# A change to a kernel

A Trainium2 kernel in Tile. Each change is traced through the code before it is run; then its result is given, and at the end why.

## The inputs

From the reference program:

~~~python
D_MODEL = 1024
BATCH = 1
SEQ = 1024
DEPTH = 2
DEC_BATCH = 1
DEC_SEQ = 32
PAST_LEN = 256
CHUNK = 64
N_A = DEPTH // 2
N_B = DEPTH - N_A
POOL_WINDOWS = (2, 4, 8, 16)
POOL_GROUP = D_MODEL // 8
POOL_WIDTH = 4 * POOL_GROUP
POOL_HIST = max(POOL_WINDOWS) - 1
N_DIFF_HEADS = 4
DIFF_HEAD_DIM = D_MODEL // 16
DIFF_V_DIM = 2 * DIFF_HEAD_DIM
DIFF_Q_WIDTH = N_DIFF_HEADS * 2 * DIFF_HEAD_DIM
DIFF_OUT_WIDTH = N_DIFF_HEADS * DIFF_V_DIM
N_MEM = 256
N_MEM_HEADS = 4
MEM_HEAD_DIM = D_MODEL // 8
MEM_WIDTH = N_MEM_HEADS * MEM_HEAD_DIM
MIX_IN = POOL_WIDTH + MEM_WIDTH
MIX_OUT = POOL_WIDTH + MEM_WIDTH
D_FF = 4 * D_MODEL
Q_BLOCK = 128
EPS = 1e-6
kernel_name = "yoco_pool_diffattn_streaming_step"
_drawn_inputs = setup_inputs
def setup_inputs(seed: int = 0) -> dict:
    key = jax.random.key(seed)
    ks = iter(jax.random.split(key, 32))
    f32 = jnp.float32
    nrm = lambda shape, s=1.0: jax.random.normal(next(ks), shape, f32) * s
    gain = lambda shape: 1.0 + 0.05 * jax.random.normal(next(ks), shape, f32)
    return {
        "x_prompt": nrm((BATCH, SEQ, D_MODEL)),
        "x_sample": nrm((DEC_BATCH, DEC_SEQ, D_MODEL)),
        "mem_prompt": nrm((BATCH, N_MEM, D_MODEL)),
        "cache_k": nrm((DEC_BATCH, PAST_LEN, N_DIFF_HEADS, DIFF_V_DIM)),
        "cache_v": nrm((DEC_BATCH, PAST_LEN, N_DIFF_HEADS, DIFF_V_DIM)),
        "cache_mem_k": nrm((DEPTH, DEC_BATCH, N_MEM, N_MEM_HEADS, MEM_HEAD_DIM)),
        "cache_mem_v": nrm((DEPTH, DEC_BATCH, N_MEM, N_MEM_HEADS, MEM_HEAD_DIM)),
        "state_pool": nrm((N_A, DEC_BATCH, POOL_HIST, POOL_WIDTH)),
        "g_attn": gain((DEPTH, D_MODEL)),
        "w_in": nrm((DEPTH, D_MODEL, MIX_IN), D_MODEL ** -0.5),
        "w_out": nrm((DEPTH, MIX_OUT, D_MODEL), MIX_OUT ** -0.5),
        "g_mem": gain((DEPTH, D_MODEL)),
        "w_mem_kv": nrm((DEPTH, D_MODEL, 2 * MEM_WIDTH), D_MODEL ** -0.5),
        "g_ffn": gain((DEPTH, D_MODEL)),
        "w_ff1": nrm((DEPTH, D_MODEL, D_FF), D_MODEL ** -0.5),
        "w_ff2": nrm((DEPTH, D_FF, D_MODEL), D_FF ** -0.5),
        "w_pool": nrm((N_A, 4, POOL_GROUP, POOL_GROUP), POOL_GROUP ** -0.5),
        "pool_scale": gain((N_A, POOL_WIDTH)),
        "lambda_qk": nrm((N_B, 4, DIFF_HEAD_DIM), 0.1),
        "g_subln": gain((N_B, DIFF_V_DIM)),
        "g_kv": gain((D_MODEL,)),
        "w_kv": nrm((D_MODEL, 2 * N_DIFF_HEADS * DIFF_V_DIM), D_MODEL ** -0.5),
        "g_final": gain((D_MODEL,)),
    }
def setup_inputs(seed=0):
    import zlib
    import numpy as np
    out = dict(_drawn_inputs(seed))
    spreads = {}
    factors = {'g_subln': 4.257}
    for name, (base, spread) in spreads.items():
        noise = np.random.default_rng([zlib.crc32(name.encode()), seed]).standard_normal(out[name].shape)
        drawn = base * np.exp(spread * noise) if base else spread * noise
        out[name] = __import__('jax').numpy.asarray(drawn.astype(out[name].dtype))
    for name, factor in factors.items():
        out[name] = (out[name] * factor).astype(out[name].dtype)
    return out
~~~

## The kernel

This version passes the check below. Parts that the changes do not touch are left out, as marked.

~~~python
import math
from contextlib import ExitStack
import numpy as np
import concourse.bass as bass
import concourse.tile as tile
from concourse import mybir
F32 = mybir.dt.float32
F32R = mybir.dt.float32r
AF = mybir.ActivationFunctionType
ALU = mybir.AluOpType
AX = mybir.AxisListType
D = 1024
SEQ = 1024
NS = 32
NT = SEQ + NS
GW = 352
NG = 3
C = 8
# ... lines 19 to 26 left out
NRAW = 6
# ... lines 28 to 34 left out
class Kern:
    def __init__(self, ctx, tc, t):
        self.ctx, self.tc, self.nc, self.t = ctx, tc, tc.nc, t
    def mm3(self, ps, ah, al, bh, bl, first, last, more=False):
        mm = self.nc.tensor.matmul
        mm(ps, lhsT=ah, rhs=bh, start=first, stop=False, skip_group_check=more)
        mm(ps, lhsT=ah, rhs=bl, start=False, stop=False, skip_group_check=more)
        self.last_mm = mm(ps, lhsT=al, rhs=bh, start=False, stop=last, skip_group_check=more)
    def split(self, hi, lo, src, lo_eng=None):
        self.nc.scalar.copy(hi, src)
        (lo_eng or self.nc.vector).tensor_tensor(lo, src, hi.bitcast(F32), ALU.subtract)
# ... lines 46 to 70 left out
    def raw_tile(self, src):
        raw = self.wpool.tile([128, 4, 128], F32, tag="wraw", name="wraw", bufs=NRAW)
        self.nc.sync.dma_start(raw.rearrange("p a b -> p (a b)"), src)
        return raw
    def weight_load(self):
# ... lines 76 to 78 left out
        if w is None:
            self.wstop = True
        else:
            self.wraw.append(([self.raw_tile(w[0][:, 512 * a:512 * a + 512]) for a in range(2)],) + w[1:])
    def part(self, src, eng):
# ... lines 84 to 86 left out
        self.nc.scalar.copy(hi, src)
        eng.tensor_tensor(lo, src, hi.bitcast(F32), ALU.subtract)
        return hi, lo
    def weight_split(self):
        nc = self.nc
        if not self.wraw:
            self.weight_load()
        if not self.wraw:
            return
        raws, gcol, eng = self.wraw.pop(0)
        if gcol is not None:
            for a, raw in enumerate(raws):
                g = self.gains[:, gcol + 4 * a:gcol + 4 * a + 4].unsqueeze(2).broadcast_to([128, 4, 128])
                nc.gpsimd.tensor_tensor(raw, raw, g, ALU.mult)
        self.wready.append([self.part(raw, eng) for raw in raws])
    def weight(self):
        while len(self.wready) < 1 + self.ahead:
            n = len(self.wready)
            self.weight_split()
            if len(self.wready) == n:
                break
        return self.wready.pop(0)
    def dense(self, ps, W, g, turn=False):
        steps = self.g_dense(ps, W, g)
        with self.tc.issue_after(self.last_mm.ins) if turn else ExitStack():
            next(steps)
        for _ in steps:
            pass
    def g_dense(self, ps, W, g, chunks=range(C)):
        for c in chunks:
            hi, lo = W[c // 4]
            self.mm3(ps, hi[:, c % 4, :], lo[:, c % 4, :], self.xh[g][:, c, :], self.xl[g][:, c, :],
                     c == 0, c == C - 1)
            yield 0.45
        if chunks[-1] == C - 1:
            self.tick()
    def stile(self):
# ... lines 124 to 132 stand in the diff
        return self.psum.tile([128, 512], F32, tag="dn", name="dn", bufs=2)
    def sctile(self):
        return self.psum.tile([128, 1024], F32, tag="sc", name="sc", bufs=2)
    def alloc_x(self, g):
        h = self.xpool.tile([128, C, GW], F32R, tag=f"xh{g}", name=f"xh{g}")
        l = self.xpool.tile([128, C, GW], F32R, tag=f"xl{g}", name=f"xl{g}")
        self.xh[g], self.xl[g] = h, l
    def after(self, tiles, fn):
        self.pend.append([tiles, fn])
    def tick(self):
        due = [x for x in self.pend if x[0] <= 1]
        self.pend = [[n - 1, fn] for n, fn in self.pend if n > 1]
        for _, fn in due:
            fn()
    def sumsq_add(self, acc, x, first, pool, N=GW, tag="sq", eng=None):
# ... lines 148 to 153 left out
        (eng or nc.vector).tensor_tensor(acc, acc, sq, ALU.add)
    def rstd(self, acc, n, r, pool=None, tile=None, out=False):
        nc = self.nc
        N = r.shape[-1]
        ps = (tile or self.stile)()[:, :N]
        acc = acc if isinstance(acc, list) else [acc]
        for i, part in enumerate(acc):
            nc.tensor.matmul(ps, lhsT=self.ones, rhs=part, start=i == 0, stop=i == len(acc) - 1)
        y = (pool or self.base).tile([128, N], F32, tag="rs_y", name="rs_y", bufs=1)
        nc.scalar.activation(y, ps, AF.Ln, bias=self.epsc, scale=1.0 / n)
        nc.scalar.activation(y, y, AF.Exp, scale=-0.5)
        nc.scalar.activation(r, y, AF.Square)
        nc.vector.scalar_tensor_tensor(r, ps, n * EPS, r, ALU.add, ALU.mult)
        nc.vector.tensor_scalar(r, r, -0.5 / n, 1.5, ALU.mult, ALU.add)
# ... lines 168 to 172 left out
    def take(self, x, g, c, gcol=None, pool=(1, 3, 5)):
        h, lo = self.xh[g][:, c, :], self.xl[g][:, c, :]
        if gcol is None:
            self.split(h, lo, x, self.nc.gpsimd if c in pool else self.nc.vector)
            return
        gain = self.gains[:, gcol + c:gcol + c + 1]
        self.nc.scalar.mul(h, x, gain)
        self.nc.vector.scalar_tensor_tensor(lo, x, gain, h.bitcast(F32), ALU.mult, ALU.subtract)
    def setup(self):
        nc, t, ctx, tc = self.nc, self.t, self.ctx, self.tc
        self.done = set()
        self.pu, self.pend, self.last_exp, self.last_add = {}, [], None, None
        self.wlist, self.wraw, self.wready, self.ahead, self.wstop = self.weights(), [], [], 1, False
        self.base = ctx.enter_context(tc.tile_pool(name="base", bufs=1))
        self.dram = ctx.enter_context(tc.tile_pool(name="dram", bufs=1, space=bass.MemoryType.DRAM))
        self.wpool = ctx.enter_context(tc.tile_pool(name="wpool", bufs=1))
        self.wdest = self.wpool, NW
        self.xpool = ctx.enter_context(tc.tile_pool(name="xpool", bufs=1))
        self.xh, self.xl, self.rs = [None] * NG, [None] * NG, [None] * NG
# ... lines 192 to 199 left out
        self.oscr = [[self.dram.tile([128, NT], F32, name=f"oscr{l}{c}") for c in range(8)] for l in range(2)]
        self.xscr = [self.dram.tile([128, C, GW], F32, name=f"xscr{g}") for g in range(NG)]
    def setup_late(self, b):
# ... lines 203 to 206 left out
        self.claim(b, (("os", 512, 2),))
        nc.sync.dma_start(self.dists, t["dists"])
        for i in range(0, 1152, 384):
            dt = b.tile([128, 384], F32, tag="os", name="dt", bufs=2)
# ... lines 211 to 214 left out
        lq = b.tile([128, 388], F32, tag="os", name="lq", bufs=2)
# ... lines 216 to 220 left out
        nc.vector.tensor_reduce(sm, pr, AX.X, ALU.add)
# ... lines 222 to 224 left out
        nc.vector.tensor_scalar(self.lam, ex[:, 0:1], ex[:, 1:2], LAM_INIT, ALU.subtract, ALU.add)
        self.gsub = b.tile([128, 1], F32, name="gsub")
        nc.vector.tensor_scalar(self.gsub, self.gains[:, GSUB:GSUB + 1], 1.0 - LAM_INIT, None, ALU.mult)
    def mem_load(self, p):
        self.mx = p.tile([128, C, 256], F32, name="memx", tag="memx")
        self.nc.sync.dma_start(self.mx, self.t["mem"])
    def mem_rstd(self, p):
        self.mr = p.tile([128, 256], F32, tag="mr", name="mr")
        acc = p.tile([128, 256], F32, tag="mks", name="macc", bufs=2)
        for c in range(C):
            self.sumsq_add(acc, self.mx[:, c, :], c == 0, p, 256, "mvs", self.nc.gpsimd)
        self.rstd(acc, D, self.mr)
    def mem_gain(self, l, p):
        for _ in self.mem_gains(l, p):
            pass
    def mem_gains(self, l, p):
        nc = self.nc
        self.mh = p.tile([128, C, 256], F32R, tag="mh", name="mh")
        self.ml = p.tile([128, C, 256], F32R, tag="ml", name="ml")
        for c in range(C):
# ... lines 245 to 253 left out
    def mem_kv(self, l, j, p):
        nc, t = self.nc, self.t
        W = self.weight()
        ps = self.dntile()[:, :256]
        for c in range(C):
            hi, lo = W[c // 4]
            self.mm3(ps, hi[:, c % 4, :], lo[:, c % 4, :], self.mh[:, c, :], self.ml[:, c, :], c == 0, c == C - 1)
# ... lines 261 to 269 left out
    def mem_v(self, l, j, s, p):
        nc, t = self.nc, self.t
        pt = self.dntile()[:, :256]
# ... lines 273 to 275 left out
        nc.scalar.copy(s2.rearrange("p a b -> p (a b)"), pt)
        nc.sync.dma_start(t["mem_v"][l, j - 4], s2)
        nc.sync.dma_start(self.vscr[l][j - 4], s2)
    def mem_project(self, l, h, p, out, qs, gate=()):
        nc = self.nc
        W = self.weight()
        for key in gate:
            yield from self.until(key)
        q = [self.qp.tile([128, 2, 512], F32R, tag="q", name="mq", bufs=self.nq) for a in range(2)]
        for g in range(NG):
            ps = self.dntile()[:, :GW]
            yield from self.g_dense(ps, W, g)
            qf = p.tile([128, GW], F32, tag="qf", name="qf", bufs=2)
            nc.vector.tensor_tensor(qf, ps, self.rs[g], ALU.mult)
            for a, lo, hi in ((0, 0, 512), (1, 512, SEQ)):
                lo, hi = max(lo, g * GW), min(hi, (g + 1) * GW)
                if lo < hi:
                    s = slice(lo - 512 * a, hi - 512 * a)
                    self.split(q[a][:, 0, s], q[a][:, 1, s], qf[:, lo - g * GW:hi - g * GW], nc.gpsimd)
            if g == NG - 1:
                nc.gpsimd.tensor_copy(qs[:, h, :], qf[:, GW - NS:])
        out[h] = q
    def mem_load_kv(self, l, h, p):
# ... lines 299 to 303 left out
        self.split(k[:, 0], k[:, 1], kr)
        vr = p.tile([128, 2, 128], F32, tag="mkr", name="mvr", bufs=1)
        nc.sync.dma_start(vr, self.vscr[l][h])
        self.split(v[:, 0], v[:, 1], vr)
        return k, v
    def mem_scores(self, p, kv, q, key):
        nc = self.nc
        k = kv[0]
        sc = self.sctile()
        for i in range(4):
            qc = slice(128 * i, 128 * i + 128)
# ... lines 315 to 322 left out
        self.done.add(key)
        yield 0.33
    def mem_values(self, l, h, half, p, kv, pr):
        nc = self.nc
        v = kv[1]
        parts = []
        for a in range(2):
            pt = self.mmtile()
            for i in range(4):
                b = 256 * i + 128 * a
                nc.tensor.transpose(pt[:, 128 * i:128 * i + 128], pr[:, b:b + 128], self.ident)
            ph = p.tile([128, 512], F32R, tag="aTh", name="aTh", bufs=2)
            pl = p.tile([128, 512], F32R, tag="aTl", name="aTl", bufs=2)
            self.split(ph, pl, pt)
            parts.append((ph, pl))
            yield 0.6
        po = self.mmtile()
# ... lines 340 to 348 stand in the diff
        vc = self.qp.tile([128, 4, 2, 128], F32, tag="q", name="mvc", bufs=self.nq)
        nc.scalar.dma_start(kc, t["cmk"][l])
# ... lines 351 to 356 stand in the diff
        nc.gpsimd.tensor_scalar(pr, pr, rs[:, 0:1], 1.0, ALU.mult, ALU.mult)
        yield from self.wait(4)
        pt = self.mmtile()[:, :256]
        for a in range(2):
            nc.tensor.transpose(pt[:, 128 * a:128 * a + 128], pr[:, 128 * a:128 * a + 128], self.ident)
        aT = p.tile([128, 256], F32, tag="aTh", name="msT", bufs=2)
        nc.scalar.copy(aT, pt)
        yield from self.wait(2)
        po = self.mmtile()[:, :128]
        for h in range(4):
            for a in range(2):
                b = 128 * a + NS * h
                nc.tensor.matmul(po[:, NS * h:NS * h + NS], lhsT=vc[:, h, a, :], rhs=aT[:, b:b + NS],
# ... lines 370 to 377 stand in the diff
            self.need(fill, qq, h)
            with self.tc.issue_after(self.last_exp.ins) if self.last_exp else ExitStack():
# ... lines 380 to 385 stand in the diff
                yield from self.mem_scores(p, kv, qq[h][half], ("m", l, h, half))
                self.later(3, self.mem_values(l, h, half, p, kv, self.mem_pr))
    def until(self, key):
        while key not in self.done:
            yield None
    def wait(self, w):
        while w > 0:
            yield 1.0
            w -= 1.0
    def drive(self, units, fill, ratio):
        self.queue, self.side, self.round = [], [], 0
        for unit in units:
            while self.step(unit, fill, ratio):
                pass
        idle = iter(())
        while self.queue or self.side:
            self.step(idle, fill, ratio)
    def step(self, unit, fill, ratio):
        w = next(unit, None)
        alive = w is not None
        owed = w or 0.0
        while self.queue and self.queue[0][0] <= self.round:
            t = next(self.queue[0][1], None)
            if t is None:
# ... lines 410 to 413 left out
        for x in list(self.side):
            t = next(x, None)
            if t is None:
# ... lines 417 to 421 left out
        while owed > 0:
            t = next(fill, -1.0)
            if t is None or t < 0:
# ... lines 425 to 427 left out
    def weave(self, main, other):
        for i, w in enumerate(main):
# ... lines 430 to 432 left out
        for _ in other:
            pass
# ... lines 435 to 437 left out
    def later(self, rounds, gen):
        self.queue.append((self.round + rounds, gen))
    def need(self, fill, where, k):
        while k not in where:
            t = next(fill, 0.0)
            assert t is not None or k in where
    def softmax(self, p, sc, P, n, W, scale, tag="pA3"):
        nc = self.nc
        st = p.tile([128, 16], F32, tag="st", name="st", bufs=4)
        pr = p.tile([128, n * W], F32, tag=tag, name="pr", bufs=2)
        nc.vector.tensor_reduce(st[:P, 0:n], sc[:P, :n * W].rearrange("p (a b) -> p a b", a=n), AX.X, ALU.max)
        nc.vector.tensor_scalar(st[:P, 4:4 + n], st[:P, 0:n], -scale, None, ALU.mult)
        for i in range(n):
            s = slice(W * i, W * i + W)
# ... lines 452 to 455 left out
    def pool_tile(self, g):
        nc, t = self.nc, self.t
        U = self.qp.tile([128, 30 + SEQ + NS], F32, tag="q", name="U", bufs=self.nq)
        nc.gpsimd.memset(U[:, 0:15], 0.0)
        if g > 1:
            nc.sync.dma_start(U[:, 15 + SEQ:30 + SEQ], t["hist"][g])
        return U
    def pool_dense(self, W, U, gg):
        ps = self.dntile()[:, :GW]
        yield from self.g_dense(ps, W, gg)
        self.pool_take(ps, U, gg)
    def pool_take(self, ps, U, gg):
        nc = self.nc
        n = min(GW, SEQ - gg * GW)
        nc.vector.tensor_tensor(U[:, 15 + gg * GW:15 + gg * GW + n], ps[:, :n], self.rs[gg][:, :n], ALU.mult)
        if n < GW:
            nc.vector.tensor_tensor(U[:, 30 + SEQ:], ps[:, n:GW], self.rs[gg][:, n:], ALU.mult)
    def pool_project(self, g, p):
        W = self.weight()
        U = self.pool_tile(g)
        for gg in range(NG):
            yield from self.pool_dense(W, U, gg)
        self.pu[g] = U
    def pool_diff(self, g, p, U, out):
        nc, t = self.nc, self.t
        w = 2 << g
        E = 30 + SEQ + NS
        nc.sync.dma_start(t["pool_p"][g], U[:, SEQ:SEQ + 15])
        nc.sync.dma_start(t["pool_s"][g], U[:, SEQ + 15 + NS:])
        yield
        src = U
        for k in range(g + 1):
            lo, sh = (2 << k) - 1, 1 << k
            dst = self.qp.tile([128, E], F32, tag="q", name="S", bufs=self.nq)
            nc.vector.tensor_tensor(dst[:, lo:], src[:, lo:], src[:, lo - sh:E - sh], ALU.add)
# ... lines 491 to 495 left out
        nc.vector.scalar_tensor_tensor(df[:, 15:15 + SEQ], src[:, 15:15 + SEQ], 1.0 / w, U[:, 15:15 + SEQ],
                                       ALU.mult, ALU.subtract)
        yield
        nc.vector.scalar_tensor_tensor(df[:, 30 + SEQ:], src[:, 30 + SEQ:], 1.0 / w, U[:, 30 + SEQ:],
                                       ALU.mult, ALU.subtract)
        nc.vector.tensor_tensor(df[:, 15:14 + w], e[:, :w - 1], U[:, 15:14 + w], ALU.subtract)
# ... lines 502 to 504 left out
        for lo, hi in ((0, 512), (512, SEQ)):
            self.split(dh[:, lo:hi], dl[:, lo:hi], df[:, 15 + lo:15 + hi])
            yield
        self.split(dh[:, SEQ:], dl[:, SEQ:], df[:, 30 + SEQ:])
    def pool_out(self, g, p, d):
# ... lines 510 to 512 left out
        for gg in range(NG):
            s = slice(gg * GW, (gg + 1) * GW)
            ps = self.mmtile()[:, :GW]
            self.mm3(ps, self.wph[:, g, :], self.wpl[:, g, :], dh[:, s], dl[:, s], True, True)
            o = p.tile([128, GW], F32, tag="os", name="po", bufs=2)
            nc.scalar.mul(o, ps, sc)
            nc.sync.dma_start(self.oscr[0][g][:, s], o)
            yield 0.45
    def mix0(self, U, mp):
        nc, t = self.nc, self.t
        with self.tc.tile_pool(name="att0", bufs=1, reuse_waits="tile") as p:
            qs = p.tile([128, 4, NS], F32, name="mqs")
            self.claim(p, (("qf", GW, 2), ("st", 16, 4), ("pA3", 1024, 2), ("aTh", 512, 2), ("aTl", 512, 2),
                           ("mkr", 256, 1), ("mk", 512, 1), ("mv", 512, 1), ("os", 512, 2)))
            self.icnt = p.tile([128, 16], F32, name="icnt")
            nc.sync.dma_start(self.icnt, t["icnt"])
            dd, qq = {}, {}
            wr = p.tile([128, 4, 128], F32, tag="pA3", name="wpr", bufs=2)
            self.wph = mp.tile([128, 4, 128], F32R, tag="wph", name="wph")
            self.wpl = mp.tile([128, 4, 128], F32R, tag="wpl", name="wpl")
            nc.sync.dma_start(wr, t["w_pool"])
            self.split(self.wph, self.wpl, wr)
            self.mem_load(mp)
            self.mix0_drive(p, mp, dd, qq, qs, U)
    def claim(self, p, tags):
        for tag, n, bufs in tags:
            p.tile([128, n], F32, tag=tag, name=tag, bufs=bufs)
    def mix0_drive(self, p, mp, dd, qq, qs, U):
        fill = self.fill0(p, mp, dd, qq, qs, U)
        self.drive([self.mem_unit(0, p, fill, qq, self.mem_sample(0, p, qs))], fill, 1.9)
        for w in fill:
            assert w is not None
    def fill0(self, p, mp, dd, qq, qs, U):
        def kv(*js):
            for j in js:
                yield from self.mem_kv(0, j, mp)
        yield from self.weave(self.pool_project(2, p), self.pool_diff(0, p, U[0], dd))
        yield from self.pool_out(0, p, dd[0])
        yield from self.weave(self.pool_project(3, p), self.mem_parts(mp))
        yield from self.weave(kv(0, 1, 2), self.pool_diff(1, p, U[1], dd))
        yield from self.pool_out(1, p, dd[1])
        yield from self.weave(kv(3, 4, 5), self.pool_diff(2, p, self.pu[2], dd))
        yield from self.pool_out(2, p, dd[2])
        yield from self.weave(kv(6, 7), self.pool_diff(3, p, self.pu[3], dd))
        yield from self.mem_project(0, 0, p, qq, qs)
        yield from self.pool_out(3, p, dd[3])
        yield from self.mem_project(0, 1, p, qq, qs)
        self.mem_gain(1, mp)
        for j in range(4):
# ... lines 562 to 570 stand in the diff
        kst = self.pd.tile([128, NT], F32, tag="kst", name="kst", bufs=1)
        for g in ORDER if h == 0 else range(NG):
            ps = self.dntile()[:, :GW]
            yield from self.g_dense(ps, W, g)
            nc.vector.tensor_tensor(kst[:, g * GW:(g + 1) * GW], ps, self.rs[g], ALU.mult)
        nc.sync.dma_start(t["kT"][h], kst)
        W = self.weight()
        if h:
            yield from self.until(("v", h - 1))
        vst = self.pd.tile([128, NT], F32, tag="vst", name="vst", bufs=1)
        for g in range(NG):
            ps = self.dntile()[:, :GW]
            yield from self.g_dense(ps, W, g)
            nc.vector.tensor_tensor(vst[:, g * GW:(g + 1) * GW], ps, self.rs[g], ALU.mult)
        nc.sync.dma_start(t["vT"][h], vst)
        W = self.weight()
        Q = []
        for g in range(NG):
            ps = self.dntile()[:, :GW]
            yield from self.g_dense(ps, W, g)
# ... lines 591 to 593 left out
            if h:
                yield from self.until(("s", h - 1, (end - 1) // 256))
            while lo < end:
                n = lo // 256
                hi = min(end, 256 * (n + 1))
                s = slice(lo - 256 * n, hi - 256 * n)
                if len(Q) == n:
                    Q.append(self.qp.tile([128, 2, 2, 256], F32R, tag="q", name="Q", bufs=self.nq))
                q = Q[n]
                for c in range(2):
                    b = slice(64 * c, 64 * c + 64)
                    self.split(q[b, c, 0, s], q[b, c, 1, s], qf[b, lo - g * GW:hi - g * GW], nc.gpsimd)
                lo = hi
                if hi == 256 * (n + 1):
                    qd = q.bitcast(F32)
                    for c in range(2):
                        b, o = slice(64 * c, 64 * c + 64), slice(64 - 64 * c, 128 - 64 * c)
                        nc.sync.dma_start(qd[o, c], qd[b, c])
            if g == NG - 1:
                nc.gpsimd.tensor_copy(smp["q"][:, h, :], qf[:, GW - NS:])
        out[h] = {"vst": vst, "kst": kst, "Q": Q}
    def diff_keys(self, h, d, p, smp):
# ... lines 616 to 619 left out
        for a in range(4):
            s = slice(256 * a, 256 * a + 256)
            nc.scalar.copy(KS[0:64, 0, s], kst[0:64, s])
            nc.scalar.copy(KS[64:128, 1, s], kst[64:128, s])
# ... lines 624 to 627 left out
    def diff_vals(self, h, d, p, smp):
# ... lines 629 to 632 left out
        for b in range(2):
            pt = self.mmtile()
# ... lines 635 to 637 left out
            self.split(V[:, 0, 4 * b:4 * b + 4, :].rearrange("p a b -> p (a b)"),
                       V[:, 1, 4 * b:4 * b + 4, :].rearrange("p a b -> p (a b)"), pt)
            yield 0.8
        pt = self.mmtile()
        nc.tensor.transpose(pt[:NS, :128], vst[:, SEQ:], self.ident)
        nc.scalar.copy(smp["v"][:, h, :], pt[:NS, :128])
        self.done.add(("v", h))
        yield 0.3
    def combine(self, p, P, W, p0, p1, r0, lr1):
        nc = self.nc
        nc.scalar.mul(p1[:P, :W], p1[:P, :W], lr1)
        nc.vector.scalar_tensor_tensor(p0[:P, :W], p0[:P, :W], r0, p1[:P, :W], ALU.mult, ALU.subtract)
    def diff_scores(self, h, pair, p, d, A):
# ... lines 651 to 654 left out
        for i in (2 * pair, 2 * pair + 1):
            qc = slice((i % 2) * 128, (i % 2) * 128 + 128)
# ... lines 657 to 659 left out
            for c in range(2):
                tile = self.sctile()
# ... lines 662 to 670 left out
                nc.vector.tensor_reduce(st[:, c:c + 1], sc, AX.X, ALU.max)
# ... lines 672 to 678 left out
                prs.append(pr)
# ... lines 680 to 686 left out
            A.append(prs[0])
            if i % 2:
                self.done.add(("s", h, pair))
            yield 0.33 * (pair + 1)
    def diff_values(self, h, pair, p, d, A):
# ... lines 692 to 694 left out
        po = None
        for kk in range(0, nk + 2, 2):
            if kk:
                if po is None:
                    po = self.mmtile()[:, :256]
                for a in range(2):
                    k = kk - 2 + a
                    self.mm3(po, V[:, 0, k, :], V[:, 1, k, :], ah[:, 256 * a:256 * a + 256],
                             al[:, 256 * a:256 * a + 256], k == 0, k == nk - 1)
            if kk < nk:
                pt = self.mmtile()
# ... lines 706 to 712 left out
                self.split(ah, al, pt)
                yield 0.9
        of = p.tile([128, 256], F32, tag="of", name="of", bufs=2)
        nc.scalar.copy(of, po)
        s = slice(256 * pair, 256 * pair + 256)
        self.side.append(self.subln(p, of, 256, lambda o: nc.sync.dma_start(self.oscr[1][h][:, s], o)))
        yield 0.6
    def subln(self, p, of, n, store):
# ... lines 721 to 725 left out
        self.rstd(sq, 128, r, p, self.mmtile)
# ... lines 727 to 729 left out
    def diff_sample(self, p, smp):
        nc, t = self.nc, self.t
        sc = self.sctile()
# ... lines 733 to 737 left out
        for h in range(4):
            for c in range(2):
                b = slice(64 * c, 64 * c + 64)
                o = sc[NS * h:NS * h + NS, 512 * c:512 * c + 288]
# ... lines 742 to 745 left out
        nc.vector.tensor_tensor(sb.rearrange("p (a b) -> p a b", a=2),
                                sc.rearrange("p (a b) -> p a b", a=2)[:, :, :288],
                                self.dists.unsqueeze(1).broadcast_to([128, 2, 288]), ALU.add)
# ... lines 749 to 752 left out
        pt = self.mmtile()
        for a in range(2):
            nc.tensor.transpose(pt[:, 128 * a:128 * a + 128], pr[:, 128 * a:128 * a + 128], self.ident)
        nc.tensor.transpose(pt[:NS, 256:384], pr[:, 256:288], self.ident)
        aT = p.tile([128, 384], F32, tag="aTh", name="dsT", bufs=2)
        nc.scalar.copy(aT[:, :256], pt[:, :256])
        nc.scalar.copy(aT[:NS, 256:], pt[:NS, 256:384])
        yield from self.wait(2)
        po = self.mmtile()[:, :128]
        for h in range(4):
            o = po[:, NS * h:NS * h + NS]
            for a in range(2):
                b = 128 * a + NS * h
                nc.tensor.matmul(o, lhsT=vc[:, h, a, :], rhs=aT[:, b:b + NS], start=a == 0, stop=False)
            nc.tensor.matmul(o, lhsT=smp["v"][:, h, :], rhs=aT[:NS, 256 + NS * h:256 + NS * h + NS],
                             start=False, stop=True)
        of = p.tile([128, 128], F32, tag="of", name="ofs", bufs=2)
        nc.scalar.copy(of, po)
        yield 0.6
        def store(o):
            for h in range(4):
                nc.sync.dma_start(self.oscr[1][h][:, SEQ:], o[:, NS * h:NS * h + NS])
        yield from self.subln(p, of, 128, store)
    def diff_unit(self, p, fill, dd, smp):
        for h in range(4):
            self.need(fill, dd, h)
# ... lines 779 to 788 left out
        self.side.append(self.diff_sample(p, smp))
    def mix1(self):
        self.nq, self.nmk = 4, 1
        with self.tc.tile_pool(name="attd", bufs=1, reuse_waits="tile") as self.pd, \
                self.tc.tile_pool(name="att1", bufs=1, reuse_waits="tile") as p:
            dd, qq = {}, {}
            self.qp = p
            self.claim(self.pd, (("kst", NT, 1), ("vst", NT, 1), ("ks", 2 * SEQ, 1), ("v", 2 * SEQ, 1), ("pA2", 768, 2),
                                 ("std", 8, 4), ("pad", 672, 1)))
            self.claim(p, (("q", 1024, self.nq), ("qf", GW, 2), ("st", 16, 4), ("pA3", 1024, 2), ("aTh", 512, 2),
                           ("aTl", 512, 2), ("mkr", 256, 1), ("mk", 512, 1), ("pad", 128, 1)))
            self.setup_late(p)
            self.claim(p, (("mv", 512, 1), ("p1", 1024, 1), ("rs_y", 256, 1), ("rs_r", 256, 1), ("sq", 256, 1),
                           ("of", 256, 2)))
            smp = {"q": p.tile([128, 4, NS], F32, name="qsd"), "k": p.tile([128, 4, NS], F32, name="ksd"),
                   "v": p.tile([NS, 4, 128], F32, name="vsd")}
            qs = p.tile([128, 4, NS], F32, name="mqs")
            fill = self.fill1(p, dd, qq, smp, qs)
            self.drive([self.diff_unit(p, fill, dd, smp), self.mem_unit(1, p, fill, qq, self.mem_sample(1, p, qs))], fill, 0.8)
    def fill1(self, p, dd, qq, smp, qs):
        for h in range(4):
            yield from self.diff_project(h, p, dd, smp)
# ... lines 811 to 830 stand in the diff
            for g in range(NG):
                nc.sync.dma_start(x[g][:, 0:3], xin[g][:, 0:3])
            for g in range(NG):
                nc.sync.dma_start(x[g][:, 3:8], xin[g][:, 3:8])
            with self.tc.tile_pool(name=f"out{l}", bufs=1, reuse_waits="tile") as po:
                self.claim(po, (("whi", 512, 2), ("wlo", 512, 2), ("xf", 4 * GW, 4)))
                self.project(l, sp, p, po, x, acc)
            with self.tc.tile_pool(name=f"h2{l}", bufs=1, reuse_waits="tile") as ph:
                self.claim(ph, (("ws", 512, 3),) + tuple((k, GW, 1) for k in ("b11", "b12", "b21", "b22", "g1")))
                self.ff(l, sp, p, ph, x, acc)
    def sum_tile(self, p, g):
        pool = p if g < 2 else self.xpool
# ... lines 843 to 851 stand in the diff
        def added(g, j, ps):
# ... lines 853 to 866 stand in the diff
            W[j] = self.weight()
        for g in range(2):
            for j in range(3, 8):
                ps = self.bank()
                self.dense(ps, W[j], g, True)
                added(g, j, ps)
            if g == 0:
                self.after(1, lambda: self.operands0(l, sp, po, x[0], acc[0]))
        more = self.operands1(l, sp, p, po, x[1], acc[1])
        for n, j in enumerate((3, 4, 5, 6, 7, 0, 1, 2)):
            ps = self.bank()
            self.dense(ps, W[j], 2, True)
            added(2, j, ps)
            if n < 3:
                self.wdest = self.wpool, NW
                W[n] = self.weight()
            if n:
                next(more, None)
        for _ in more:
            pass
# ... lines 887 to 892 left out
    def operand(self, name, pool, tag):
        self.X[name] = pool.tile([128, 2, 4, GW], F32R, tag=tag, name=name)
    def put(self, name, s, src, pool=False):
        self.split(self.X[name][:, 0, s, :], self.X[name][:, 1, s, :], src[:, s, :], self.nc.gpsimd if pool else None)
    def normed(self, l, g, x, half, po):
        out = po.tile([128, 4, GW], F32, tag="xf", name="xf", bufs=4)
        for c in range(0, 4, 2):
            for i in (c, c + 1):
                self.norm(l, g, x, 4 * half + i, out[:, i, :])
            yield out, slice(c, c + 2)
    def operands0(self, l, sp, po, x, acc):
        self.rs[0] = self.rstd(acc, D, self.new_rs(0), out=True)
        self.X, self.x0 = {}, []
        for half, name in enumerate(("B11", "B21")):
            self.operand(name, sp, f"s{half}")
            for out, s in self.normed(l, 0, x, half, po):
                self.put(name, s, out)
            self.x0.append(out)
    def operands1(self, l, sp, p, po, x, acc):
        def sub(out, a, b):
            for s in (slice(0, 2), slice(2, 4)):
# ... lines 914 to 917 left out
        self.operand("B22", sp, "s2")
        for name, tag in (("T1", "xh0"), ("T2", "xl0"), ("T3", "xh1"), ("T4", "xl1")):
            self.operand(name, self.xpool, tag)
        for b22, s in self.normed(l, 1, x, 1, po):
            self.put("B22", s, b22)
        yield
        for b12, s in self.normed(l, 1, x, 0, po):
            pass
# ... lines 926 to 930 left out
    def operands2(self, l, ph, x, acc):
        self.rs[2] = self.rstd(acc, D, self.new_rs(2), out=True)
        yield
        self.alloc_x(2)
        for c in range(C):
            xg = self.norm(l, 2, x, c, ph.tile([128, GW], F32, tag="h2h", name="xf", bufs=5))
            self.split(self.xh[2][:, c, :], self.xl[2][:, c, :], xg, self.nc.gpsimd if c % 2 else None)
            yield
    def ff(self, l, sp, p, ph, x, acc):
        self.l, self.p, self.ph = l, p, ph
        self.at, self.jobs = 0, []
        self.wdest = self.wpool, NW
# ... lines 943 to 951 left out
        self.plan_last(sp)
        self.jobs.sort(key=lambda x: x[0])
        while self.jobs[0][0] < 0:
            self.jobs.pop(0)[1]()
        self.D = [self.dntile()[:, :GW] for _ in range(2)]
        third = self.operands2(l, ph, x[2], acc[2])
        for _ in self.ff1_first():
# ... lines 959 to 962 left out
        for b in range(1, NB):
            for _ in self.ff1(b):
# ... lines 965 to 967 left out
        for _ in second:
            pass
# ... lines 970 to 976 left out
    def job(self, at, fn):
        self.jobs.append((at, fn))
# ... lines 979 to 986 left out
    def plan_weights(self, kind, b, at, loads, sums, parts):
# ... lines 988 to 991 left out
        def add(k):
            S[k] = S[2] if k == 4 else self.ph.tile([128, 4, 128], F32, tag="ws", name="ws", bufs=3)
            x, y, op = ((2, 3, ALU.add), (1, 0, ALU.subtract), (0, 2, ALU.subtract), (1, 2, ALU.subtract))[k - 1]
            x = S[1] if k == 2 else raw(x)
            y = S[2] if k == 4 else raw(y)
            nc.vector.tensor_tensor(S[k], x, y, op)
# ... lines 998 to 1000 left out
        if kind == "a" and b == 0:
            for k in range(4):
                self.job(-20, lambda k=k: self.block(kind, b, k))
            for k in ("A11", "A12", 1, 2, "S1", "S2", 3, 4, "S4", "S3", "A22", "A21"):
                self.job(-10, lambda k=k: add(k) if isinstance(k, int) else part(k))
            return
        for k, o in enumerate(loads):
# ... lines 1008 to 1015 left out
        pool, tag, bufs = {"p1": (self.xpool, "rs0", 1), "u2": (self.xpool, "rs1", 1), "G2": (self.xpool, "rs2", 1),
                           "T4": (self.xpool, "acc2", 1), "u3": (self.p, "acc0", 1), "T1": (self.p, "acc1", 1),
                           "T2": (self.p, "sq", 2), "T3": (self.p, "sq", 2),
                           "G1": (self.ph, "g1", 1) if b % 2 else (self.base, "rs_y", 1)}.get(
            k, (self.ph, k.lower(), 1))
# ... lines 1021 to 1026 left out
    def steps(self, ps, b, a, x, first=True, last=True, more=False):
# ... lines 1028 to 1036 left out
        yield from self.steps(ps, b, a, x, first=False, more=True)
# ... lines 1038 to 1041 left out
    def copy(self, k, ps):
        out = self.role(k)
        self.nc.scalar.copy(out, ps)
        return out
# ... lines 1046 to 1111 left out
    def ff2_pair(self, b, x):
        nc = self.nc
        H = self.H[b]
        X = [self.xtile()[:, :GW] for _ in range(4)]
        def add(g, j, u, ps):
            xj = x[g][:, j + 4 * u, :]
            nc.vector.tensor_tensor(xj, xj, ps, ALU.add)
        def product(ps, a, k, j, first=True, last=True, more=False):
# ... lines 1120 to 1144 left out
        for n, j in ((1, 0), (0, 0), (1, 1), (0, 1), (2, 0), (0, 2), (2, 1), (1, 2), (0, 3), (1, 3), (2, 2), (2, 3)):
# ... lines 1146 to 1154 left out
            add(1, j, 2 - n, Y[j])
# ... lines 1156 to 1159 left out
    def plan_last(self, sp):
        place = []
        def late(k):
            n = len(place) % 4
            t = sp.tile([128, 4, 2, GW], F32R, tag=f"s{len(place) // 4}", name="h2") if n == 0 else place[-1]
            place.append(t)
# ... lines 1166 to 1180 left out
    def ff2_last(self, l, p, x):
        nc = self.nc
        acc = [self.sum_tile(p, g) for g in range(NG)]
        rows = [(b, i) for b in range(NWB, NB) for i in range(2)]
        for g in ORDER:
            if l == 0:
                self.alloc_x(g)
            for j in range(8):
                ps = (self.dntile if j % 2 else self.mmtile)()[:, :GW]
                for n, (b, i) in enumerate(rows):
# ... lines 1191 to 1195 left out
                nc.vector.tensor_tensor(xj, xj, ps, ALU.add)
# ... lines 1197 to 1202 left out
                if l == 0:
                    self.take(xj, g, j, pool=())
# ... lines 1205 to 1216 left out
    def finish(self, l, g, p, x, acc):
# ... lines 1218 to 1220 left out
        if l:
            for c in range(C):
# ... lines 1223 to 1229 left out
    def x_sums(self, g, xg, p):
        acc = p.tile([128, GW], F32, tag="acc", name=f"acc{g}", bufs=3)
        for c in range(C):
            self.sumsq_add(acc, xg[:, c, :], c == 0, p)
        return acc
    def warm(self, p, n):
        w = p.tile([128, 512], F32R, name="warm")
        self.nc.vector.memset(w.bitcast(F32), 1.0)
        ps = self.sctile()[:, 512:]
        for _ in range(n):
            self.nc.tensor.matmul(ps, lhsT=w[:, :128], rhs=w, start=True, stop=True)
    def start(self, U):
        nc, t, tc = self.nc, self.t, self.tc
        with tc.tile_pool(name="pre", bufs=1, reuse_waits="tile") as pre:
            x = [pre.tile([128, C, GW], F32, name=f"x{g}") for g in reversed(range(NG))][::-1]
            W = [[], []]
            raws = []
            src = next(self.wlist)[0]
            for a in range(2):
                raw = self.wpool.tile([128, 4, 128], F32, tag="wraw", name="wraw", bufs=NRAW)
                nc.scalar.dma_start(raw.rearrange("p a b -> p (a b)"), src[:, 512 * a:512 * a + 512])
                raws.append(raw)
# ... lines 1252 to 1259 left out
            for g in range(2):
                nc.sync.dma_start(U[g][:, 15 + SEQ:30 + SEQ], t["hist"][g])
# ... lines 1262 to 1264 left out
            self.alloc_x(0)
            for a in range(2):
                W[0].append(self.part(raws[a], nc.vector))
                for c in range(4 * a, 4 * a + 4):
                    self.take(x[0][:, c, :], 0, c, GA)
            self.weight_split()
            W[1] = self.wready.pop(0)
            banks = [[self.dntile(), self.mmtile()] for _ in range(2)]
            sc = self.sctile()
            banks.append([sc[:, :512], sc[:, 512:]])
            acc = []
            for g in range(NG):
                if g:
                    self.alloc_x(g)
                    for c in range(C):
                        self.take(x[g][:, c, :], g, c, GA)
                for k in range(2):
                    for _ in self.g_dense(banks[g][k][:, :GW], W[k], g):
                        pass
                    if g == NG - 1:
                        self.factors(acc, k, banks, U)
                acc.append(self.x_sums(g, x[g], pre))
            self.factors(acc, 2, banks, U)
    def factors(self, acc, g, banks, U):
        with self.tc.issue_after(self.last_mm.ins):
            self.rstd(acc[g], D, self.new_rs(g))
        for k in range(2):
            self.pool_take(banks[g][k], U[k], g)
# ... lines 1293 to 1312 stand in the diff
    y = np.arange(1152)[None, :] - YOFF
    dtab = -np.abs(pidx - y).astype(np.float32)
    vis = (y // 64) <= (pidx // 64)
    dtab = np.where(vis, dtab, np.float32(-2.0 ** 100)).astype(np.float32)
    dists = -np.abs(PAST + np.arange(NS)[:, None] - np.arange(PAST + NS)[None, :]).astype(np.float32)
    dists = np.concatenate([dists * np.float32(8.0 * s) for s in SLOPES])
    icnt = np.broadcast_to((1.0 / np.arange(1, 17, dtype=np.float32)).astype(np.float32), (128, 16))
    return {"ident": ident, "dtab": dtab, "dists": dists, "icnt": np.ascontiguousarray(icnt)}
def _pack_in(w):
    d, n = w.shape
    return w.reshape(d // 128, 128, n // 128, 128).transpose(2, 1, 0, 3).reshape(n // 128, 128, d)
def _tokens(xp, xs):
    x = np.concatenate([xp[0], xs[0]], axis=0)
    return x.reshape(NG, GW, C, 128).transpose(0, 3, 2, 1)
def _cols(*vs):
    return np.concatenate([np.asarray(v).reshape(-1, 128).T for v in vs], axis=1)
def kernel(**inputs):
# ... lines 1330 to 1334 left out
    arr["mem"] = a["mem_prompt"][0].reshape(256, C, 128).transpose(2, 1, 0)
# ... lines 1336 to 1349 left out
    outs = {"y": (NG, 128, C, GW), "mem_k": (2, 4, 128, 256), "mem_v": (2, 4, 128, 2, 128),
# ... lines 1351 to 1373 left out
~~~

## The check

Each version is built for the chip and then run in the instruction-level simulator with its race detector on. The run must end, and the outputs must be finite and agree with the reference within bounds. A version can fail by a data race, a semaphore race, a deadlock, NaN or inf, wrong values, a read of memory that it has not written, or a refusal by the build. The simulator fills memory that was never written with NaN and refuses most reads of bytes that still belong to an earlier tile. Tile gives a tile its slot at its first write; tiles of one tag take their slots in the order in which the code first writes them, while other ready work may be reordered; a deadlock over slots is found when the kernel is built.

## Change 1, to the kernel above

~~~diff
--- before.py
+++ after.py
@@ -124,9 +124,13 @@
         return self.xtile() if self.xbanks else self.sctile()[:, :512]
     def xtile(self):
         return self.psum.tile([128, 512], F32, tag="xb", name="xb", bufs=4)
-    def banks(self, name, xbanks):
+    def banks(self, xbanks):
+        if self.psum_pool:
+            self.psum_pool.__exit__(None, None, None)
+        self.n_pools += 1
         self.xbanks = xbanks
-        return self.tc.tile_pool(name=name, bufs=1, space=bass.MemoryType.PSUM, reuse_waits="tile")
+        self.psum_pool = self.tc.tile_pool(name=f"ps{self.n_pools}", bufs=1, space=bass.MemoryType.PSUM, reuse_waits="tile")
+        self.psum = self.psum_pool.__enter__()
     def mmtile(self):
         return self.psum.tile([128, 512], F32, tag="mm", name="mm", bufs=2)
     def dntile(self):
@@ -340,9 +344,17 @@
         for a in range(2):
             self.mm3(po, v[:, 0, a], v[:, 1, a], parts[a][0], parts[a][1], a == 0, a == 1)
             yield 0.65
-        o = p.tile([128, 512], F32, tag="os", name="mo", bufs=2)
-        nc.scalar.copy(o, po)
-        nc.sync.dma_start(self.oscr[l][4 + h][:, 512 * half:512 * half + 512], o)
+        if h < 3:
+            o = p.tile([128, 512], F32, tag="os", name="mo", bufs=2)
+            nc.scalar.copy(o, po)
+            nc.sync.dma_start(self.oscr[l][4 + h][:, 512 * half:512 * half + 512], o)
+            self.done.add(("o", l, h, half))
+            return
+        for g in range(NG):
+            a, b = max(512 * half, g * GW), min(512 * half + 512, (g + 1) * GW)
+            if a < b:
+                s = slice(a - g * GW, b - g * GW)
+                self.split(self.xh[g][:, C - 1, s], self.xl[g][:, C - 1, s], po[:, a - 512 * half:b - 512 * half])
     def mem_sample(self, l, p, qs):
         nc, t = self.nc, self.t
         kc = self.qp.tile([128, 4, 256], F32, tag="q", name="mkc", bufs=self.nq)
@@ -351,6 +363,7 @@
         nc.scalar.dma_start(vc, t["cmv"][l])
         yield from self.wait(3)
         sc = self.stile()
+        self.done.add(("m", l, "s"))
         for h in range(4):
             nc.tensor.matmul(sc[NS * h:NS * h + NS, :256], lhsT=qs[:, h, :], rhs=kc[:, h, :], start=True, stop=True)
         pr, rs = self.softmax(p, sc, 128, 1, 256, SC_MEM)
@@ -370,8 +383,11 @@
                                  start=a == 0, stop=a == 1)
         o = p.tile([128, 4, NS], F32, tag="os", name="oss", bufs=2)
         nc.scalar.copy(o.rearrange("p a b -> p (a b)"), po)
-        for h in range(4):
+        for h in range(3):
             nc.sync.dma_start(self.oscr[l][4 + h][:, SEQ:], o[:, h, :])
+        s = slice(GW - NS, GW)
+        self.split(self.xh[2][:, C - 1, s], self.xl[2][:, C - 1, s], o[:, 3, :])
+        self.done.add(("o", l, "s"))
         yield 0.6
     def mem_unit(self, l, p, fill, qq, sample):
         for h in range(4):
@@ -380,6 +396,7 @@
                 kv = self.mem_load_kv(l, h, p)
             self.last_exp = None
             if h == 3:
+                self.need(fill, self.done, ("x", l))
                 self.side.append(sample)
             for half in range(2):
                 yield from self.backlog(2)
@@ -562,9 +579,11 @@
             yield from self.mem_kv(1, j, mp)
         yield from self.mem_project(0, 2, p, qq, qs)
         yield from self.mem_project(0, 3, p, qq, qs, [("m", 0, 0, 1)])
+        self.new_x(0)
         for j in range(4, 8):
             yield from self.mem_kv(1, j, mp)
         self.tick()
+        yield from self.open_tiles(0)
     def diff_project(self, h, p, out, smp):
         nc, t = self.nc, self.t
         W = self.weight()
@@ -811,20 +830,41 @@
         gates = [[("s", 3, 1)], [("s", 3, 3)], [("m", 1, 0, 1)], [("m", 1, 1, 1)]]
         for h in range(4):
             yield from self.mem_project(1, h, p, qq, qs, gates[h])
+        self.new_x(1)
+        yield from self.open_tiles(1)
+    def new_x(self, l):
+        for g in range(NG):
+            self.alloc_x(g)
+        self.done.add(("x", l))
+    def open_tiles(self, l):
+        W = self.W = {}
+        self.open = []
+        for c in range(C - 1):
+            if c > 3:
+                for key in (("o", l, c - 4, 0), ("o", l, c - 4, 1), ("o", l, "s")):
+                    yield from self.until(key)
+            self.head(l, c)
+            if c < 3:
+                W[c] = self.weight()
+        places = [(0, 0), (0, 1), (0, 2), (1, 0), (1, 1), (1, 2)]
+        for n, (g, j) in enumerate(places):
+            if n == 2:
+                yield from self.until(("m", l, 3, 1))
+                X = [t[:, 512 * i:512 * i + 512] for t in (self.sctile(), self.sctile()) for i in range(2)]
+            ps = (self.dntile() if n < 2 else X[n - 2])[:, :GW]
+            self.open.append((g, j, ps))
+            yield from self.g_dense(ps, W[j], g, range(C - 1))
+    def head(self, l, c):
+        for g in range(NG):
+            o = self.wpool.tile([128, 512], F32, tag="wraw", name="o", bufs=NRAW)[:, :GW]
+            self.nc.sync.dma_start(o, self.oscr[l][c][:, g * GW:(g + 1) * GW])
+            self.take(o, g, c)
     def tail(self, l):
         nc, t = self.nc, self.t
         xin = t["xT"] if l == 0 else self.xscr
         with self.tc.tile_pool(name=f"s{l}", bufs=1, reuse_waits="tile") as sp, \
                 self.tc.tile_pool(name=f"ff{l}", bufs=1, reuse_waits="tile") as p:
-            o = [sp.tile([128, C, GW], F32, tag=f"s{g}", name=f"o{g}") for g in range(NG)]
-            for cs in (range(7), range(7, 8)):
-                for g in range(NG):
-                    for c in cs:
-                        nc.sync.dma_start(o[g][:, c, :], self.oscr[l][c][:, g * GW:(g + 1) * GW])
-            for g in range(NG):
-                self.alloc_x(g)
-                for c in range(C):
-                    self.take(o[g][:, c, :], g, c)
+            self.claim(sp, tuple((f"s{g}", C * GW, 1) for g in range(NG)))
             x = [p.tile([128, C, GW], F32, name=f"x{g}") for g in range(NG)]
             acc = [self.sum_tile(p, g) for g in range(NG)]
             self.claim(p, (("sq", GW, 2),))
@@ -843,9 +883,7 @@
         return pool.tile([128, GW], F32, tag=f"acc{g}", name=f"acc{g}")
     def bank(self):
         self.turn += 1
-        if self.turn < 8:
-            return (self.xtile if self.turn < 4 else self.dntile if self.turn < 6 else self.mmtile)()[:, :GW]
-        return (self.dntile, self.dntile, self.mmtile, self.mmtile)[self.turn % 4]()[:, :GW]
+        return (self.mmtile, self.mmtile, self.dntile, self.dntile)[self.turn % 4]()[:, :GW]
     def project(self, l, sp, p, po, x, acc):
         nc = self.nc
         self.turn = -1
@@ -853,14 +891,12 @@
             nc.vector.tensor_tensor(x[g][:, j, :], x[g][:, j, :], ps, ALU.add)
             self.sumsq_add(acc[g], x[g][:, j, :], j == first[g], p, eng=nc.gpsimd if g < 1 else None)
         first = (0, 0, 3)
-        W = {j: self.weight() for j in range(3)}
-        open_ = [(g, j, self.bank()) for g in range(2) for j in range(3)]
-        for cs in (range(7), range(7, 8)):
-            for g, j, ps in open_:
-                for _ in self.g_dense(ps, W[j], g, cs):
-                    pass
-                if cs[-1] == 7:
-                    added(g, j, ps)
+        W = self.W
+        for g, j, ps in self.open:
+            for _ in self.g_dense(ps, W[j], g, range(C - 1, C)):
+                pass
+            added(g, j, ps)
+        self.banks(True)
         self.ahead = 0
         for j in range(3, 8):
             self.wdest = (po, 2) if j == 7 else (self.wpool, NW)
@@ -1293,20 +1329,20 @@
     def run(self):
         self.setup()
         self.nq, self.nmk = 6, 1
+        self.psum_pool, self.n_pools = None, 0
+        self.banks(False)
         with self.tc.tile_pool(name="mem", bufs=1, reuse_waits="tile") as mp:
             self.claim(mp, (("wph", 512, 1), ("wpl", 512, 1), ("memx", 2048, 1), ("mh", 2048, 1), ("ml", 2048, 1),
                             ("mr", 256, 1), ("mks", 256, 2), ("mvs", 256, 2)))
             with self.tc.tile_pool(name="mq0", bufs=1, reuse_waits="tile") as self.qp:
                 U = [self.pool_tile(g) for g in range(2)]
-                with self.banks("ps0", False) as self.psum:
-                    self.start(U)
-                    self.mix0(U, mp)
-        with self.banks("ps1", True) as self.psum:
-            self.tail(0)
-        with self.banks("ps2", False) as self.psum:
-            self.mix1()
-        with self.banks("ps3", True) as self.psum:
-            self.tail(1)
+                self.start(U)
+                self.mix0(U, mp)
+        self.tail(0)
+        self.banks(False)
+        self.mix1()
+        self.tail(1)
+        self.psum_pool.__exit__(None, None, None)
 def _tables():
     ident = np.eye(128, dtype=np.float32)
     pidx = np.arange(128)[:, None]
~~~

### Trace

1. The hunks, in order.
   - `banks` now closes the current PSUM pool and enters `ps{n}`.
   - `mem_values`: h = 3 splits `po` into chunk 7 of `xh`/`xl`. h < 3 marks `("o",l,h,half)`.
   - `mem_sample`: head 3 goes to `xh[2][:,7,320:352]`. It marks `("m",l,"s")` and `("o",l,"s")`.
   - `mem_unit`: at h = 3 it needs `("x",l)`.
   - `fill0` and `fill1` gain `new_x` and `open_tiles`.
   - `head`: the oscr reads go through tag `wraw`.
   - `tail` drops the o tiles and claims s0 to s2.
   - `bank` rotates over mm and dn only.
   - `project` finishes chunk 7 of the pairs in `self.open`, then calls `banks(True)`.
   - `run` opens and closes pools by hand.

2. Banks. `banks(False)` gives mm 2 + dn 2 + sc 2×2 = 8 banks, and `banks(True)` gives mm 2 + dn 2 + xb 4 = 8. The six open places use both dn tiles and four halves of two sc tiles. `t[:, 512 * i:512 * i + 512]` is 2 KiB, so each half is one bank. The Trainium skill's PSUM page says `first_mm` clears the whole bank on the quadrants written. Each place has its own bank, so no start clears another group.

3. Is the old pool closed while an open sum is still needed? In `project` every listed pair gets `range(C - 1, C)` and `added` before `self.banks(True)`, and the new pool waits tile by tile. Between `open_tiles` and that call nothing in `tail` takes PSUM. Closed. The exit is out of nesting order with the SBUF pools, but it concerns another memory; what the builder does there is not printed.

4. Chunk 7 indices. For half 0, g0 gets 0:352 from `po` 0:352 and g1 gets 0:160 from 352:512. For half 1, g1 gets 160:352 from `po` 0:192 and g2 gets 0:320 from 192:512. The sample fills 320:352. All 3 × 352 columns are covered. The split is ScalarE reading PSUM, then VectorE with one PSUM and one SBUF input, which is legal.

5. `new_x` comes after the last `mem_project` of each layer, so no later dense reads the old x under the new name. Its chunk 7 is first written after `("x",l)`, because of the `need` at h = 3. `qq[3]` and `("x",l)` are set in one `next`, so the assertion in `need` holds even when the next yield is None.

6. `head`: `wraw` holds 512 fp32 per partition under either shape, 2048 bytes. Only `:GW` is written and read. `weight_split` emits its split at once, so no printed line parks raw tiles in all six slots. Heads 4 to 6 wait for both halves and the sample. Heads 0 to 3 wait for no key: in layer 0 `pool_out` precedes them in the same generator. In layer 1 the stores come from `subln` and `diff_sample` on `side`. `mem_project(1,3)` waits for `("m",1,1,1)`, many rounds after `diff_unit`, so they are probably emitted first; some of their lines are left out, so this stays open.

7. Who runs `open_tiles` to its end? Layer 0: `mix0_drive` calls `drive` and then `for w in fill: assert w is not None`. All keys are set by then, so six places are listed with chunks 0 to 6. Layer 1: the last line of `mix1` is `self.drive([...], fill, 0.8)`, and `def fill1` follows directly. No line drains `fill`. Before the change this sufficed, because `need(fill, qq, 3)` pulled the last part of `fill1`. Now 42 dense steps and the heads come after it.

8. Can `drive` itself exhaust it? `drive` ends with `while self.queue or self.side: self.step(idle, fill, ratio)`, and `step` pulls `fill` only `while owed > 0`. The work owed comes from yields of units, queue and side; the exact scaling by `ratio` is left out. The cost to pay is 6 × 7 × 0.45 = 18.9.

9. The time available: no place starts before c = 6 passes `until(("o",1,2,1))`, which is set at the end of `mem_values` for h = 2, half 1. Left then are about one score yield of 0.33 and the values of h = 3, two halves, each yielding 0.6, 0.6, 0.65, 0.65, or 2.5. That is about 5.3 in total. Scaled by 0.8 it is about 4.3, and divided by 0.8 about 6.7. `mem_sample` has ended by then, since c = 4 waits for `("o",1,"s")`.

10. Counting steps with rounding up: a yield of 0.6 or 0.65 draws two steps of 0.45 under either scaling, so 8 × 2 plus one is about 17. Places (0,0) and (0,1) take 14, and (0,2) gets about three. Place (1,0) would be opened on the 22nd pull. 42 is far out of reach. The generator is then dropped with `self.open` short.

11. What `project(1)` does with that. `for g, j, ps in self.open` runs only the listed pairs. A half-run entry such as (0,2) gets chunk 7 without its middle chunks. Pairs (1,0), (1,1), (1,2) get no `added`: the later loop covers `range(3, 8)` for g below 2, so nothing else produces j = 0 to 2 there. `x[1][:, 0:3]` therefore misses the mixer term.

12. The sum of squares of group 1: `added` passes `j == first[g]` with `first = (0, 0, 3)`, so `acc[1]` is initialised only by pair (1,0). Without it the first access is `added(1, 3, ps)` with `first` False, ending in `tensor_tensor(acc, acc, sq, ALU.add)`. That reads `acc[1]`, a tile from the pool `ff1`, which no printed line wrote before. Its bytes are fresh or still carry an earlier tile of the attention pools. Had (1,0) been reached, the missing (1,1) and (1,2) would still give finite wrong sums.

13. Remaining: `bank` in `project` cycles mm, mm, dn, dn in the new pool, each tile read by `added`; two slots per tag suffice. `self.W[0..2]` are taken before the first yield, so the weight order is kept.

14. Weighing: the undrained `fill1` is certain from printed lines; only how many places open depends on left-out arithmetic. By the count, (1,0) never opens, so the read of the unwritten `acc[1]` in the second tail is met before any output is compared. Wrong values are the second possibility. Forecast: failure by a read of memory that was never written.

Verdict before the run: it reads memory that it has not written, or goes out of bounds (chance of passing: 5 in 100).

### Result

The version read memory that it had not written, or went out of bounds.

~~~text
RuntimeError: Attempt to read data for sbuf tensor acc1_15775 (id: 2288) accessed memory that's potentially conflicting with
  - mvr_15485 (line 309, 
~~~

## Trying a fix

Steps 7 to 12 found it: `mix1` leaves `fill1` undrained. `acc1_15775` is `sum_tile`'s accumulator for group 1, read before initialisation; line 309 is `mvr` in `mem_load_kv`, whose bytes it reuses. The message is cut there. The repair must finish `fill` before `mix1` returns.

~~~diff
--- before.py
+++ after.py
@@ -825,4 +825,6 @@
             fill = self.fill1(p, dd, qq, smp, qs)
             self.drive([self.diff_unit(p, fill, dd, smp), self.mem_unit(1, p, fill, qq, self.mem_sample(1, p, qs))], fill, 0.8)
+            for w in fill:
+                assert w is not None
     def fill1(self, p, dd, qq, smp, qs):
         for h in range(4):
~~~

After `drive`, every awaited key is set, so the loop can finish all six places with chunks 0 to 6. `project(1)` then initialises `acc[1]` through pair (1,0). Both `sc` tiles and both `dn` tiles stay open, but no later attention work needs them. The remaining risk is a hidden ordering fault in the layer 1 heads, which wait for no diff store key; the long projection before them makes that unlikely. Chance of passing: 88 in 100.

The patched version passed the check.

The run confirms that the added loop closes the read of `acc1` and that all outputs agree; the patched version was not run on a chip. The loop cures the fault: the short list in `self.open` is completed before `project` uses it. It adds no wait and gives up no part of the change. `mix0_drive` already drains `fill0`, so no other printed place needs mending. The pass does not prove an order between the layer 1 heads and the diff stores by key.

## Why change 1 failed

The deciding rule comes from the code together with the message: `step` pulls `fill` only `while owed > 0`, so `drive` can return with the generator unfinished. The pair (1, 0), which the generator had yet to put in `self.open`, is then missing there, and `project` never emits the `added` that first writes `acc[1]`.

A chip would be harmed too (not run): the code shows the accumulator summing onto leftover bytes and the missing blocks of `x[1]` losing their mixer term.

Before the change, `need(fill, qq, h)` pulled the last part of `fill1`.

The trace in hindsight. The forecast before the first run was right. Step 7 decided it, by comparing the end of `mix0_drive` with the end of `mix1`; step 12 followed the short list to `acc[1]`.

Step 9 is false in "`mem_sample` has ended by then": `("o",l,"s")` is added before the last `yield 0.6`, so that work can remain. It adds about two pulls to the 17 of step 10, 19 against the 22 needed, and the finding stands.

The budget in steps 9 and 10 rested on left-out lines for scaling, side work and `backlog`. The failing run bears out that (1, 0) was not opened, not the exact count. The patched version shows that the heads of step 6 and the pool exit of step 3 pass the check. The `x[1]` blocks that step 11 found missing are produced in it.

To carry over. When a change appends work to a generator that is pulled only as filler, check that some line pulls it to its end before its results are used, in each layer that uses it, and find which first write depends on that work.
